# A change to a kernel

A Trainium2 kernel in raw Bass. Each change is traced through the code before it is run; then its result is given, and at the end why.

## The inputs

From the reference program:

~~~python
D_MODEL = 1024
BATCH = 1
SEQ = 512
DEPTH = 1
DEC_BATCH = 8
DEC_SEQ = 4
PAST_LEN = 4096
PAGE_SIZE = 128
N_HEADS_A = 4
D_A = D_MODEL
HEAD_DIM = D_A // N_HEADS_A
CHUNK = 64
D_B = D_MODEL
CONV_WIDTH = 3
N_KEYS = 128
N_EXPERTS = N_KEYS * N_KEYS
N_RHEADS = 8
D_KEY = 256
D_HALF = D_KEY // 2
TOPK = 16
TOKEN_BLOCK = 128
EPS = 1e-6
IN_COLS = 4 * D_A + 2 * N_HEADS_A + 3 * D_B + 2 * D_MODEL
kernel_name = "hybrid_mlstm_shortconv_peer_step"
_drawn_inputs = setup_inputs
def setup_inputs(seed: int = 0) -> dict:
    key = jax.random.key(seed)
    ks = jax.random.split(key, 24)
    f32 = jnp.float32
    nrm = lambda k, shp, sc: jax.random.normal(k, shp, f32) * sc
    return {
        "x_prompt": nrm(ks[0], (BATCH, SEQ, D_MODEL), 1.0),
        "x_sample": nrm(ks[1], (DEC_BATCH, DEC_SEQ, D_MODEL), 1.0),
        "state_mlstm_C": nrm(ks[2], (DEPTH, DEC_BATCH, N_HEADS_A, HEAD_DIM, HEAD_DIM), HEAD_DIM ** -0.5),
        "state_mlstm_n": nrm(ks[3], (DEPTH, DEC_BATCH, N_HEADS_A, HEAD_DIM), 0.1),
        "state_mlstm_m": nrm(ks[4], (DEPTH, DEC_BATCH, N_HEADS_A), 1.0),
        "state_conv": nrm(ks[5], (DEPTH, DEC_BATCH, CONV_WIDTH - 1, D_B), 1.0),
        "norm_mix": 1.0 + nrm(ks[6], (DEPTH, D_MODEL), 0.05),
        "w_in": nrm(ks[7], (DEPTH, D_MODEL, IN_COLS), D_MODEL ** -0.5),
        "b_if": jnp.concatenate([nrm(ks[8], (DEPTH, N_HEADS_A), 0.1),
                                 3.0 + nrm(ks[9], (DEPTH, N_HEADS_A), 0.5)], axis=-1),
        "head_norm": 1.0 + nrm(ks[10], (DEPTH, N_HEADS_A, HEAD_DIM), 0.05),
        "w_out_a": nrm(ks[11], (DEPTH, D_A, D_MODEL), D_A ** -0.5),
        "w_out_b": nrm(ks[12], (DEPTH, D_B, D_MODEL), D_B ** -0.5),
        "conv_w": nrm(ks[13], (DEPTH, CONV_WIDTH, D_B), CONV_WIDTH ** -0.5),
        "w_o": nrm(ks[14], (DEPTH, D_MODEL, D_MODEL), D_MODEL ** -0.5),
        "norm_ffn": 1.0 + nrm(ks[15], (DEPTH, D_MODEL), 0.05),
        "w_query": nrm(ks[16], (DEPTH, D_MODEL, N_RHEADS * D_KEY), D_MODEL ** -0.5),
        "sub_keys1": nrm(ks[17], (DEPTH, N_RHEADS, N_KEYS, D_HALF), D_HALF ** -0.5),
        "sub_keys2": nrm(ks[18], (DEPTH, N_RHEADS, N_KEYS, D_HALF), D_HALF ** -0.5),
        "expert_u": nrm(ks[19], (DEPTH, N_EXPERTS, D_MODEL), D_MODEL ** -0.5),
        "expert_v": nrm(ks[20], (DEPTH, N_EXPERTS, D_MODEL), N_RHEADS ** -0.5),
        "norm_final": 1.0 + nrm(ks[21], (D_MODEL,), 0.05),
    }
def setup_inputs(seed=0):
    import zlib
    import numpy as np
    out = dict(_drawn_inputs(seed))
    spreads = {}
    factors = {}
    for name, (base, spread) in spreads.items():
        noise = np.random.default_rng([zlib.crc32(name.encode()), seed]).standard_normal(out[name].shape)
        drawn = base * np.exp(spread * noise) if base else spread * noise
        out[name] = __import__('jax').numpy.asarray(drawn.astype(out[name].dtype))
    for name, factor in factors.items():
        out[name] = (out[name] * factor).astype(out[name].dtype)
    return out
~~~

## The kernel

This version passes the check below. Parts that the changes do not touch are left out, as marked.

~~~python
from contextlib import ExitStack
import concourse.bass as bass
from concourse import mybir
F32 = mybir.dt.float32
F32R = mybir.dt.float32r
BF16 = mybir.dt.bfloat16
U32 = mybir.dt.uint32
ALU = mybir.AluOpType
ACT = mybir.ActivationFunctionType
AX_X = mybir.AxisListType.X
P = 128
D = 1024
KT = D // P
SEQ = 512
NSEQ, DSEQ = 8, 4
NSAM = NSEQ * DSEQ
NTOK = SEQ + NSAM
ROW2 = 36
E_MAX = 1e38
HALF = NTOK // 2
H = 4
DH = D // H
HT = DH // P
SB = SEQ // P
NB = SB + 1
RH = 8
NKEY = 128
TOPK = 16
EPS = 1e-6
NEG = -3.0e38
CHUNKS = NKEY
RING = 4
T_Q, T_K, T_V, T_GB, T_GA, T_CONV = (KT * n for n in range(6))
T_WB, T_O, T_WA, T_WO, T_WQ = (T_CONV + KT * n for n in range(3, 8))
T_U = T_WQ + 2 * RH
T_VV = T_U + CHUNKS
T_END = T_VV + CHUNKS
AHEAD = RING - 1
NG = 128
NX = 32
ND = NTOK - NG - NX
B_START = (0, P, 2 * P, ND + NX, ND)
B_SIZE = (P, P, P, NG, NX)
B_GATHER, B_EXTRA = 3, 4
B_DENSE = (0, 1, 2)
ROUTED = (B_GATHER,) + B_DENSE + (B_EXTRA,)
SLOTS = RH * TOPK
FOLD = P // NX
XSLOTS = SLOTS // FOLD
DOTS = SLOTS + XSLOTS
FETCHES = 2 * DOTS
AREA = 64
CAND = AREA + 4 * (TOPK - 4)
UNIT = 4
GROUPS = 12
GTOK = ND // GROUPS
# ... lines 57 to 73 stand in the diff
LAST = 4
TURN_X2 = 100
FINISH = (B_GATHER, 0, B_EXTRA, 1, 2)
UNITS_PER_TILE = 2
assert ND % (GROUPS * PAIR) == 0 and PAIRS % (SPAN - 1) == 0 and U1 + PAIRS // (SPAN - 1) * SPAN < CHUNKS
assert NSEQ == UNITS_PER_TILE * RING and H * RING == 2 * KT and T_U % RING == 0 and T_L % RING == 0
def pair_of(t):
    g, r = divmod(t - U1, SPAN)
    n = g * (SPAN - 1) + r
    return n if g >= 0 and r < SPAN - 1 and n < PAIRS else None
def rows_of():
    n, out, last = ROUTE_DOTS * len(FETCH_TILES), {}, None
# ... lines 86 to 92 stand in the diff
        n += m
        if n == DOTS:
            last = t
    return out, last, n
def units_of():
    out, first, last = {}, 2 * KT + 3, 2 * KT * KT
    for n in range(H * NSEQ):
        out.setdefault(divmod(first + n * (last - first) // (H * NSEQ), KT), []).append(n)
    return out
OUTS = {
    "o_y": (NTOK, D), "o_cp": (H, P, HT, DH), "o_np": (P, H * HT), "o_mp": (H, 1),
    "o_convp": (P, KT, 2), "o_cs": (H * NSEQ, P, HT, DH), "o_ns": (P, H * HT, NSEQ),
    "o_ms": (H, NSEQ), "o_convs": (P, KT, NSEQ, 2),
}
def build(nc, x, urows, vrows, wtiles, wgate, keysT, c0T, n0T, m0, conv0, vecs, gfin, bif, outs):
    ctx = ExitStack()
    with ctx:
        def sem(name):
            return ctx.enter_context(nc.semaphore(name))
        A = KT * NTOK * 4
        base = (nc.sbuf_base + 63) // 64 * 64
        at = {"p": base}
        def put(name, shape, dt=F32, offset=None):
            size = 2 if dt is BF16 else 4
            for s in shape[1:]:
                size *= s
            if offset is None:
                offset = at["p"]
                at["p"] += (size + 31) // 32 * 32
            return nc.alloc_sbuf_tensor_at(name, list(shape), dt, offset=offset)
        w_raw = [put(f"w_raw{r}", [P, KT, P]) for r in range(RING)]
        w_hi = [put(f"w_hi{r}", [P, KT, P], F32R) for r in range(RING)]
        w_lo = [put(f"w_lo{r}", [P, KT, P], F32R) for r in range(RING)]
        ident = put("ident", [P, P])
        ones = put("ones", [P, P])
        causal = put("causal", [P, P])
        iota = put("iota", [P, P])
        iota16 = put("iota16", [P, TOPK])
        sel = put("sel", [ROW2, H, P], F32R)
        sam_mask = put("sam_mask", [NSAM, NSEQ, DSEQ])
        seq_mask = put("seq_mask", [NSAM, NSEQ])
        vec = put("vec", [P, 7, KT])
        G_MIX, G_HEAD, G_CONV, G_FFN, G_FINAL = 0, 1, 2, 5, 6
        bias_if = put("bias_if", [P, 1])
        m0_sb = put("m0_sb", [H, NSEQ])
        conv0_sb = put("conv0_sb", [P, KT, NSEQ, 2])
        convp_sb = put("convp_sb", [P, KT, 2])
        convs_sb = put("convs_sb", [P, KT, NSEQ, 2])
        n0_sb = put("n0_sb", [P, H * HT, NSEQ])
        np_sb = put("np_sb", [P, H * HT])
        ns_sb = put("ns_sb", [P, H * HT, NSEQ])
        a_col = put("a_col", [P, NB, H])
        dec_col = put("dec_col", [P, NB, H])
        eps_col = put("eps_col", [P, 1])
        ms_sb = put("ms_sb", [H, NSEQ])
        mp_sb = put("mp_sb", [H, 1])
        R0 = (at["p"] + 63) // 64 * 64
        R = [R0 + k * A for k in range(8)]
        T0 = R0 + 8 * A
        TSIZE = nc.sbuf_usable_end - T0
        L0 = R[7] + 2 * D * 4
# ... lines 154 to 164 left out
        assert 2 * SB * D * 4 + HT * DH * 4 <= 2 * A
# ... lines 166 to 175 left out
        gain_row = put("gain_row", [P, D], F32, R[1])
# ... lines 177 to 180 left out
        assert 4096 * (1 + NB) + 4096 <= 2 * A
# ... lines 182 to 195 left out
        HI_ROWS, LO_ROWS = slice(0, H), slice(32, ROW2)
# ... lines 197 to 209 left out
        assert 4352 + 5248 + STR * 2048 <= TSIZE and 2 * D * 4 + STR * 2048 <= A
# ... lines 211 to 215 left out
        ROWS = [slice(n * NSAM, (n + 1) * NSAM) for n in range(3)]
# ... lines 217 to 273 left out
        assert t1 <= e0 + 16384 and spare + 16384 <= E0 + 51200 and R[6] + 8192 + KT * NG * 4 <= R[3] + 51200 + GRING * 4096
# ... lines 275 to 284 left out
        assert e0 + 1024 <= nc.sbuf_usable_end, (e0 + 1024, nc.sbuf_usable_end)
        first, last = GROUPS % 2, (GROUPS - 1) % 2
        pa_at = E0 + first * NKEY * GTOK * 4
        PA = [put(f"pa{n}", [P, 2, ND], F32, pa_at + n * 2 * ND * 4) for n in range(2)]
        PG = [put(f"pg{n}", [P, GROUPS, GSET * GTOK], F32, (E0 + last * NKEY * GTOK * 4, spare)[n]) for n in range(2)]
        P_hi = [put(f"p_hi{n}", [P, 2, ND], F32R, pa_at + (4 + 2 * n) * ND * 4) for n in range(2)]
        assert 8 * ND <= NKEY * GTOK and GSET * ND <= NKEY * GTOK and spare + GSET * ND * 4 <= E0 + 51200
        assert TSIZE >= 15 * 1024, TSIZE
        A_dram = nc.dram_tensor("a_scratch", (CHUNKS // 2, P, 2, ND), F32).ap()
        G_dram = nc.dram_tensor("g_scratch", (GROUPS, P, NKEY, GTOK), F32).ap()
# ... lines 295 to 306 left out
        tile_done = sem("tile_done")
# ... lines 308 to 348 left out
        g_done, g_used = sem("gate_units_done"), sem("gate_units_used")
        g_stored = [sem(f"g_stored{n}") for n in range(2)]
        a_stored = [sem(f"a_stored{n}") for n in range(ARING)]
        pa_in = [sem(f"pa_in{n}") for n in range(2)]
        pg_in = [sem(f"pg_in{n}") for n in range(2)]
        p_made, p_hi_made, p_lo_made = sem("p_made"), sem("p_hi_made"), sem("p_lo_made")
        gain_in, x2_turned, x2_kept = sem("gain_loaded"), sem("x2_turned"), sem("x2_kept")
        down_done, extra_done, y_squared, y_summed = sem("down_done"), sem("extra_done"), sem("y_squared"), sem("y_summed")
        y_made, stored = sem("y_made"), sem("stored")
        def y_part(b, f):
            if b == B_GATHER:
                return y_tok[0:NG, f * D // 2:(f + 1) * D // 2]
            return bank(EXTRA_ACC[f] if b == B_EXTRA else ACC[b][f])[0:B_SIZE[b], :]
        def wait_lo(eng, t):
            if t < T_L:
                eng.wait_ge(lo_made, t + 1)
            else:
                eng.wait_ge(lo2_made, t - T_L + 1)
        block = ctx.enter_context(nc.Block())
        @block.sync
        def _(sp):
            sp.dma_start(vec[:, :, :], vecs).then_inc(vec_in, 16)
            def load_x(k):
                sp.dma_start(flat(X)[:, k, :], x[:, k, :]).then_inc(x_in[k], 16)
            def load_tile(group, r):
                sp.dma_start(w_raw[r][:, :, :], wtiles[group * RING + r]).then_inc(raw_in[r], 16)
            def load_tiles(first, last):
                with sp.Fori(first, last) as i:
                    for r in range(RING):
                        sp.wait_ge(lo_made, i * RING + (r - RING + 1))
                        load_tile(i, r)
            for k in range(KT // 2):
                load_x(k)
            load_tile(0, 0)
            for k in range(KT // 2, KT):
                load_x(k)
            for r in range(1, RING):
                load_tile(0, r)
            for dst, src in ((bias_if[:, :], bif), (m0_sb[:, :], m0),
                             (conv0_sb[:, :, :, :], conv0), (n0_sb[:, :, :], n0T)):
                sp.dma_start(dst, src).then_inc(consts_in, 16)
            sp.dma_start(wg_raw[:, :, :], wgate).then_inc(wg_in, 16)
            load_tiles(1, (T_GB + RING) // RING)
            def load_c0(n):
                sp.dma_start(c0_ring[n % STR][:, :, :], c0T[n]).then_inc(c0_in[n % STR], 16)
            units = units_of()
            for t in range(2 * KT):
                sp.wait_ge(lo_made, T_GB + t + 1)
                load_tile((T_GB + t) // RING + 1, t % RING)
                if t == 1:
                    sp.wait_ge(st_done, 2 * H)
                    sp.wait_ge(hsq_used, H)
                    sp.wait_ge(head_done, H)
                    for n in range(STR):
                        load_c0(n)
                for k in range(KT):
                    for n in units.get((t, k), ()):
                        sp.wait_ge(cn_made, n + 3)
                        sp.dma_start(outs["o_cs"][n], cn_ring[n % STR][:, :, :]).then_inc(cn_stored[n % STR], 16)
                        if n + STR < H * NSEQ:
                            load_c0(n + STR)
            load_tiles((T_CONV + RING) // RING, (T_WA + RING) // RING)
            sp.wait_ge(out_used, T_WA + 2)
            sp.dma_start(flat(X_again), x).then_inc(xa_in, 16)
            load_tiles((T_WA + RING) // RING, (T_WO + RING) // RING)
            sp.wait_ge(t_lo, KT * 3)
            sp.dma_start(keys_sb[:, :, :], keysT).then_inc(keys_in, 16)
            load_tiles((T_WO + RING) // RING, (T_L + RING) // RING)
# ... lines 417 to 449 stand in the diff
                ("o_ms", ms_sb[:, :], rows_made, 1), ("o_ns", ns_sb[:, :, :], sam_hn, 1),
                ("o_convp", convp_sb[:, :, :], t_lo, KT), ("o_convs", convs_sb[:, :, :, :], t_lo, KT),
            ):
                sp.wait_ge(ready, count)
                sp.dma_start(outs[name], src).then_inc(stored, 16)
                n_out += 1
            for n, b in enumerate(FINISH):
                rows = slice(B_START[b], B_START[b] + B_SIZE[b])
                for f in range(2):
                    cols = slice(f * D // 2, (f + 1) * D // 2)
                    sp.wait_ge(y_made, 2 * n + f + 1)
                    sp.dma_start(outs["o_y"][rows, cols], y_out[b][0:B_SIZE[b], cols]).then_inc(stored, 16)
                    n_out += 1
            sp.wait_ge(stored, 16 * n_out)
            for n in range(STR):
                sp.wait_ge(cn_stored[n], 16 + 16 * (H * NSEQ // STR))
            sp.wait_ge(cout_stored, 16 * H)
        @block.gpsimd
        def _(pool):
            pool.memset(ones[:, :], 1.0).then_inc(masks_step, 1)
            pool.memset(ident[:, :], 0.0).then_inc(masks_step, 1)
            pool.memset(causal[:, :], 1.0).then_inc(masks_step, 1)
            pool.memset(sel_f[:, :, :], 0.0).then_inc(masks_step, 1)
            pool.memset(sam_mask[:, :, :], 1.0).then_inc(masks_step, 1)
            pool.memset(seq_mask[:, :], 1.0).then_inc(masks_step, 1)
            pool.memset(eps_col[:, :], EPS).then_inc(masks_step, 1)
            pool.iota(iota[:, :], [[1, NKEY]], base=0, channel_multiplier=0,
                      allow_small_or_imprecise_dtypes=True).then_inc(masks_step, 1)
            pool.iota(iota16[:, :], [[1, TOPK]], base=0, channel_multiplier=0,
                      allow_small_or_imprecise_dtypes=True).then_inc(masks_step, 1)
            pool.wait_ge(masks_step, 9)
            pool.affine_select(out=ident[:, :], in_=ident[:, :], compare_op=ALU.not_equal, fill=1.0,
                               base=0, pattern=[[-1, P]], channel_multiplier=1).then_inc(masks_step, 1)
            pool.affine_select(out=causal[:, :], in_=causal[:, :], compare_op=ALU.is_ge, fill=0.0,
                               base=0, pattern=[[1, P]], channel_multiplier=-1).then_inc(masks_step, 1)
            pool.affine_select(out=sel_f[:, :, :], in_=sel_f[:, :, :], compare_op=ALU.not_equal, fill=1.0,
                               base=0, pattern=[[-1, H], [0, P]], channel_multiplier=1).then_inc(masks_step, 1)
            pool.affine_select(out=sam_mask[:, :, :], in_=sam_mask[:, :, :], compare_op=ALU.is_ge, fill=0.0,
                               base=0, pattern=[[DSEQ, NSEQ], [1, DSEQ]], channel_multiplier=-1).then_inc(masks_step, 1)
            pool.affine_select(out=seq_mask[:, :], in_=seq_mask[:, :], compare_op=ALU.is_ge, fill=0.0,
                               base=0, pattern=[[-DSEQ, NSEQ]], channel_multiplier=1).then_inc(masks_step, 1)
            pool.wait_ge(masks_step, 14)
            pool.affine_select(out=sam_mask[:, :, :], in_=sam_mask[:, :, :], compare_op=ALU.is_ge, fill=0.0,
                               base=0, pattern=[[-DSEQ, NSEQ], [0, DSEQ]], channel_multiplier=1).then_inc(masks_made, 1)
            pool.affine_select(out=seq_mask[:, :], in_=seq_mask[:, :], compare_op=ALU.is_ge, fill=0.0,
                               base=DSEQ - 1, pattern=[[DSEQ, NSEQ]], channel_multiplier=-1).then_inc(masks_made, 1)
            pool.affine_select(out=sel_f[:, :, :], in_=sel_f[:, :, :], compare_op=ALU.not_equal, fill=1.0,
                               base=-32, pattern=[[-1, H], [0, P]], channel_multiplier=1).then_inc(masks_made, 1)
            def low_part(i, r):
                pool.wait_ge(hi_made, i * RING + (r + 1))
                nc.gpsimd.tensor_tensor(w_lo[r % RING][:, :, :], w_raw[r % RING][:, :, :],
                                        w_hi[r % RING][:, :, :].bitcast(F32), ALU.subtract).then_inc(lo_made, 1)
            with pool.Fori(0, T_GB // RING) as i:
                for r in range(RING):
                    low_part(i, r)
            for r in range(AHEAD):
                low_part(0, T_GB + r)
            steps = [0]
            def step(ins):
                steps[0] += 1
# ... lines 510 to 537 left out
            low_part(0, T_GB + AHEAD)
            with pool.Fori(T_GB // RING + 1, T_U // RING) as i:
                for r in range(RING):
                    low_part(i, r)
# ... lines 542 to 551 left out
            for t in range(U1):
                low_part(0, T_U + t)
                if t in FETCH_TILES:
                    k = FETCH_TILES.index(t)
# ... lines 556 to 559 left out
            for n in range(ROUTE_DOTS * len(FETCH_TILES), FETCHES):
                fetch(n)
        @block.tensor
        def _(pe):
            def project(i, t, hi, lo, before=None, after=None):
# ... lines 565 to 567 left out
                for k in range(KT):
# ... lines 569 to 576 left out
                    if k == KT - 1:
                        mm.then_inc(tile_done, 1)
# ... lines 579 to 587 left out
            def sum_squares(base, out, part, order=range(KT)):
                for n, k in enumerate(order):
                    pe.wait_ge(sq_made, base + n + 1)
                    for a in range(2):
                        mm = nc.tensor.matmul(out[:, 512 * a:512 * a + HALF], ones[:, :], part(k)[:, a, :],
# ... lines 593 to 721 left out
            def state_unit(n):
                h, u = divmod(n, NSEQ)
# ... lines 724 to 784 left out
            pe.wait_ge(out_used, T_U + 2)
# ... lines 786 to 793 left out
            def gate_unit(n):
# ... lines 795 to 801 left out
                mm.then_inc(g_done, 1)
# ... lines 803 to 811 left out
            for c in range(CHUNKS):
                t = T_U + c
# ... lines 814 to 816 left out
                for k in range(KT):
# ... lines 818 to 821 left out
                    if k == KT - 1:
                        mm.then_inc(tile_done, 1)
                    if two is not None and k % 4 == 3:
                        gate_unit(2 * two + k // 4)
                if c in TURN_TILES:
                    turn_choice(TURN_TILES.index(c))
# ... lines 828 to 833 left out
            pe.wait_ge(g_used, GROUPS * UPG)
# ... lines 835 to 844 left out
            def down(c, b, f):
                r, s = (T_VV + c) % RING, c // 2 % 2
                tokens, cols = slice(B_START[b], B_START[b] + B_SIZE[b]), slice(KT // 2 * f, KT // 2 * (f + 1))
                for x_part, w in ((P_hi, w_hi), (P_hi, w_lo), (P_lo, w_hi)):
                    mm = nc.tensor.matmul(bank(ACC[b][f]), x_part[s][:, c % 2, tokens],
                                          w[r][:, cols, :].rearrange("p k f -> p (k f)"), start=False,
                                          stop=(c == CHUNKS - 1 and w is w_hi and x_part is P_lo), skip_group_check=True)
                return mm
            for c in range(CHUNKS - LAST):
                wait_lo(pe, T_VV + c)
                pe.wait_ge(p_lo_made, c // 2 + 1)
# ... lines 856 to 859 left out
            for b in B_DENSE:
                if b == 0:
                    for c in range(CHUNKS - LAST, CHUNKS):
                        wait_lo(pe, T_VV + c)
                        pe.wait_ge(p_lo_made, c // 2 + 1)
# ... lines 865 to 867 left out
                    pe.wait_ge(out_used, T_VV + 2)
# ... lines 869 to 874 left out
                else:
                    for f in range(2):
                        for c in range(CHUNKS - LAST, CHUNKS):
# ... lines 878 to 880 left out
        def _(act):
# ... lines 882 to 886 left out
            def weights_hi(i, t):
                r = t % RING
                act.wait_ge(raw_in[r], i * 16 + 16 * (t // RING + 1))
                if t >= RING or not isinstance(i, int):
                    act.wait_ge(tile_done, i * RING + (t - RING + 1))
                nc.scalar.activation(w_hi[r][:, :, :], w_raw[r][:, :, :], ACT.Copy).then_inc(hi_made, 1)
            def tile_phase(t0, n, step):
                with act.Fori(0, n // RING) as i:
                    for r in range(RING):
                        weights_hi(i, t0 + r + AHEAD)
                        step(i, t0, r)
            def wait_tile(i, t):
                act.wait_ge(tile_done, i * RING + (t + 1))
# ... lines 900 to 930 left out
            for t in range(T_Q, T_K):
                weights_hi(0, t + AHEAD)
# ... lines 933 to 936 left out
            for t in range(T_K, T_V):
                weights_hi(0, t + AHEAD)
# ... lines 939 to 954 left out
            with act.Fori(T_V // RING, 3 * KT // RING) as i:
                for r in range(RING):
                    weights_hi(i, AHEAD + r)
            for n in range(2 * NB):
                b, q = divmod(n, 2)
# ... lines 960 to 1000 left out
            for r in range(RING):
                weights_hi(0, T_GB + r + AHEAD)
# ... lines 1003 to 1018 left out
            with act.Fori(1, 2 * KT // RING) as i:
                for r in range(RING):
                    weights_hi(i, T_GB + r + AHEAD)
# ... lines 1022 to 1031 left out
            with act.Fori(0, 2) as i:
                for m in range(4):
                    for q in range(3):
                        t = 3 * m + q
                        weights_hi(3 * i, T_CONV + t + AHEAD)
# ... lines 1037 to 1083 left out
            for r in range(RING):
                weights_hi(0, T_WQ + r + AHEAD)
                step_query(0, T_WQ, r)
            with act.Fori(1, 2 * RH // RING) as i:
                for r in range(RING):
                    weights_hi(i, T_WQ + r + AHEAD)
                    step_query(i, T_WQ, r)
            keep_scores(0, 2 * RH - 1)
            def spread_indices(k):
                n = B_SIZE[ROUTED[k]]
                act.wait_ge(ind_made, k + 1)
                nc.scalar.activation(ind_x[0:n, :, :, :], small["indf"][0:n, :, :].unsqueeze(3)
                                     .broadcast_to([n, 2 * RH, TOPK, TOPK]), ACT.Copy).then_inc(ind_spread, 1)
            def softmax_exp(k):
                n = B_SIZE[ROUTED[k]]
                gate = row_gate[0:NG, :] if k == 0 else small[f"gate_{(k - 1) % 2}"][0:n, :, :]
                act.wait_ge(sm_arg, k + 1)
                nc.scalar.activation(gate, gate, ACT.Exp).then_inc(sm_exp, 1)
            def keep_unit(n):
                act.wait_ge(g_done, n + 1)
                g, col = n // UPG, UNIT * (n % UPG)
                if g >= 2 and col == 0:
                    act.wait_ge(g_stored[g % 2], 16 * (g // 2))
                nc.scalar.activation(G_st[g % 2][:, :, col:col + UNIT], bank(4 + n % 4).rearrange("p (q k) -> p k q", q=UNIT),
                                     ACT.Copy).then_inc(g_used, 1)
                if n % UPG == UPG - 1:
                    act.wait_ge(g_used, n + 1)
                    act.dma_start(G_dram[g], G_st[g % 2][:, :, :]).then_inc(g_stored[g % 2], 16)
            def gate_onehots(m):
                act.wait_ge(onehot_made, m + 1)
                for q in range(PAIR):
                    t = PAIR * m + q
                    ins = nc.scalar.activation(A1[m % OH][:, q, :], A1[m % OH][:, q, :], ACT.Copy, scale=gT[:, t:t + 1])
                    if q % UNIT == UNIT - 1:
                        ins.then_inc(onehot_gated, 1)
            def expert_act(c):
                t = T_U + c
                act.wait_ge(tile_done, t + 1)
                if c >= ARING:
                    act.wait_ge(a_stored[c % ARING], 16 * (c // ARING))
                nc.scalar.activation(A_ring[c % ARING][:, :], pair[t % 2][:, 0:ND], ACT.Gelu).then_inc(out_used, 1)
                act.wait_ge(out_used, t + 3)
                act.dma_start(A_dram[c // 2][:, c % 2, :], A_ring[c % ARING][:, :]).then_inc(a_stored[c % ARING], 16)
            def product_hi(i):
                act.wait_ge(p_made, i + 1)
                if i >= 2:
                    act.wait_ge(down_done, 2 * i - 2)
                nc.scalar.activation(P_hi[i % 2][:, :, :], PA[i % 2][:, :, :], ACT.Copy).then_inc(p_hi_made, 1)
            last_dot = rows_of()[1]
            for c in range(CHUNKS):
                two = pair_of(c)
                weights_hi(0, T_U + c + AHEAD)
                if c in SPREAD_TILES:
                    spread_indices(SPREAD_TILES.index(c))
                if c in EXP_TILES:
                    softmax_exp(EXP_TILES.index(c))
                if pair_of(c + 1) is not None:
                    gate_onehots(pair_of(c + 1))
                if c == last_dot + 2:
                    act.wait_ge(rows_used, DOTS)
                    nc.scalar.activation(row_act[:, :], row_act[:, :], ACT.Gelu)
# ... lines 1145 to 1151 stand in the diff
                    keep_unit(2 * two + 1)
            for c in range(CHUNKS):
                t = T_VV + c + AHEAD
                if t < T_END:
                    act.wait_ge(raw_in[t % RING], 16 * (t // RING + 1))
                    if c:
                        act.wait_ge(down_done, c)
                    else:
                        act.wait_ge(tile_done, T_VV)
                    nc.scalar.activation(w_hi[t % RING][:, :, :], w_raw[t % RING][:, :, :], ACT.Copy).then_inc(hi_made, 1)
                if c % 2 == 0 and c + 2 < CHUNKS:
                    product_hi(c // 2 + 1)
            for n, b in enumerate(FINISH):
                rows = slice(0, B_SIZE[b])
                for f in range(2):
                    if b == B_GATHER:
                        act.wait_ge(rows_used, FETCHES)
                    elif b == B_EXTRA:
                        act.wait_ge(extra_done, 1)
                    else:
                        act.wait_ge(down_done, CHUNKS - LAST + 2 * b + f + 1)
                    nc.scalar.activation(y_out[b][rows, f * D // 2:(f + 1) * D // 2], y_part(b, f), ACT.Square,
                                         accum_out=y_ss[rows, b, f:f + 1]).then_inc(y_squared, 1)
                act.wait_ge(y_summed, n + 1)
                nc.scalar.activation(y_rs[0:B_SIZE[b], b:b + 1], y_sum[0:B_SIZE[b], b:b + 1], ACT.Sqrt,
                                     bias=eps_col[0:B_SIZE[b], 0:1], scale=1.0 / D).then_inc(std_made, 1)
        @block.vector
        def _(dve):
            links = [0]
            def link(ins):
                links[0] += 1
                ins.then_inc(dve_chain, 1)
                dve.wait_ge(dve_chain, links[0])
            def inverse(base):
                dve.wait_ge(std_made, base // KT + 1)
                link(nc.vector.reciprocal(rs[:, :, :], rs[:, :, :]))
            def split_low(base, k):
                dve.wait_ge(hh_made, base + k + 1)
                nc.vector.tensor_tensor(H_lo[:, k, :, :], ht[k % 2][:, :, :], H_hi[:, k, :, :].bitcast(F32),
                                        ALU.subtract).then_inc(hl_made, 1)
            def split(src, gain, base, k):
                if k >= 2:
                    dve.wait_ge(hl_made, base + k - 1)
                nc.vector.scalar_tensor_tensor(out=ht[k % 2][:, :, :], in0=src[:, k, :, :], scalar=vec[:, gain, k:k + 1],
                                               in1=rs[:, :, :], op0=ALU.mult, op1=ALU.mult).then_inc(ht_made, 1)
                if k:
                    split_low(base, k - 1)
                if k == KT - 1:
                    split_low(base, k)
            dve.sem_inc(out_used, 2)
            dve.wait_ge(vec_in, 16)
            for k in range(KT):
                dve.wait_ge(xh_made, k + 1)
                nc.vector.scalar_tensor_tensor(out=XG_lo[:, k, :, :], in0=X[:, k, :, :], scalar=vec[:, G_MIX, k:k + 1],
                                               in1=XG_hi[:, k, :, :].bitcast(F32), op0=ALU.mult,
                                               op1=ALU.subtract).then_inc(xl_made, 1)
            inverse(0)
            for t in range(T_Q, T_K):
                dve.wait_ge(tile_done, t + 1)
                nc.vector.tensor_tensor(Q[:, t, :, :], pv[t % 2], rs[:, :, :], ALU.mult).then_inc(out_used, 1)
                for k in range(3 * (t - 1), min(KT, 3 * t)) if t else ():
# ... lines 1213 to 1223 left out
            F = slice(32, 32 + H)
            HS = slice(0, H)
# ... lines 1226 to 1271 left out
            def tile_phase(t0, n, step):
                with dve.Fori(0, n // RING) as i:
                    for r in range(RING):
                        dve.wait_ge(tile_done, i * RING + (t0 + r + 1))
# ... lines 1276 to 1286 left out
            for n in range(2 * NB):
                b, q = divmod(n, 2)
# ... lines 1289 to 1409 left out
            with dve.Fori(0, 2) as i:
                for m in range(4):
# ... lines 1412 to 1420 left out
                    dve.wait_ge(tile_done, i * 12 + (T_CONV + 3 * m + 2))
# ... lines 1422 to 1438 left out
                    dve.wait_ge(tile_done, i * 12 + (T_CONV + 3 * m + 3))
# ... lines 1440 to 1469 left out
            def first16(j):
                dve.wait_ge(sc_used, j + 3)
                for half in range(2):
                    c = slice(8 * half, 8 * half + 8)
# ... lines 1474 to 1498 left out
            def route(k):
# ... lines 1500 to 1518 left out
                for half in range(2):
                    c = slice(8 * half, 8 * half + 8)
# ... lines 1521 to 1551 left out
                for part in (8, 4, 2):
                    link(nc.vector.tensor_tensor(eq[0:n, :, 0:part, :], eq[0:n, :, 0:part, :], eq[0:n, :, part:2 * part, :],
# ... lines 1554 to 1563 left out
                heads_of = [slice(q * RH // FOLD, (q + 1) * RH // FOLD) for q in range(FOLD)]
# ... lines 1565 to 1571 left out
                link(nc.vector.reciprocal(zsum[0:n, :, 0], zsum[0:n, :, 0]))
                if b == B_EXTRA:
                    for q, hh in enumerate(heads_of):
                        nc.vector.tensor_tensor(folded(x_gate, q), gate[:, hh, :],
                                                zsum[0:n, hh, :].broadcast_to([n, RH // FOLD, TOPK]), ALU.mult)
                else:
                    ins = nc.vector.tensor_tensor(gate, gate, zsum[0:n, :, :].broadcast_to([n, RH, TOPK]), ALU.mult)
                    if b != B_GATHER:
                        ins.then_inc(choice_made, 1)
            def keep_choice(m):
                b = B_DENSE[m]
                n = B_SIZE[b]
                cols = slice(B_START[b], B_START[b] + n)
                dve.wait_ge(ct_done, m + 1)
                nc.vector.tensor_copy(i21T[:, 1, cols], bank(1)[:, 0:n])
                nc.vector.tensor_copy(i21T[:, 0, cols], bank(1)[:, P:P + n])
                nc.vector.tensor_copy(gT[:, cols], bank(1)[:, 2 * P:2 * P + n]).then_inc(ct_used, 1)
            def dot(n):
                g = erow[n % GRING]
                dve.wait_ge(rows_in[n % GRING], 16 * (n // GRING + 1))
                h, act_of = (h_tok, row_act[:, n:n + 1]) if n < SLOTS else (h_x, x_act[:, n - SLOTS:n - SLOTS + 1])
                nc.vector.tensor_tensor_reduce(out=g[:, :], in0=g[:, :], in1=h[:, :], scale=1.0, scalar=0.0, op0=ALU.mult,
                                               op1=ALU.add, accum_out=act_of).then_inc(rows_used, 1)
            def low_part(t):
                r = t % RING
                dve.wait_ge(hi_made, t + 1)
                nc.vector.tensor_tensor(w_lo[r][:, :, :], w_raw[r][:, :, :], w_hi[r][:, :, :].bitcast(F32),
                                        ALU.subtract).then_inc(lo2_made, 1)
            def onehots(m):
                if m >= OH:
                    dve.wait_ge(g_done, 2 * (m - OH) + 2)
                wide = [P, 2, PAIR, NKEY]
                nc.vector.tensor_tensor(O2A1[m % OH][:, :, :, :], iota[:, :].unsqueeze(1).unsqueeze(1).broadcast_to(wide),
                                        i21T[:, :, PAIR * m:PAIR * (m + 1)].unsqueeze(3).broadcast_to(wide),
                                        ALU.is_equal).then_inc(onehot_made, 1)
            route(0)
            for k in range(1, NB):
                route(k)
                if k >= 2:
                    keep_choice(k - 2)
                for n in range(ROUTE_DOTS * (k - 1), ROUTE_DOTS * k):
                    dot(n)
            dve.wait_ge(ct_used, 1 + len(B_DENSE))
            def begin_rows():
                dve.wait_ge(row_gelu, 1)
                dve.wait_ge(rows_used, DOTS)
                dve.wait_ge(x2_turned, 1)
                nc.vector.tensor_copy(y_tok[0:NG, 0:D // 2], bank(1)[0:NG, :])
                nc.vector.tensor_copy(y_tok[0:NG, D // 2:D], bank(3)[0:NG, :]).then_inc(x2_kept, 1)
                nc.vector.memset(y_x[:, :], 0.0)
                nc.vector.tensor_tensor(x_gate[:, :], x_gate[:, :], x_act[:, :], ALU.mult)
                link(nc.vector.tensor_tensor(row_gate[:, :], row_gate[:, :], row_act[:, :], ALU.mult))
            def add_row(n):
                if n == DOTS:
                    begin_rows()
                g, v = erow[n % GRING], n - DOTS
                y, weight = (y_tok, row_gate[:, v:v + 1]) if v < SLOTS else (y_x, x_gate[:, v - SLOTS:v - SLOTS + 1])
                dve.wait_ge(rows_in[n % GRING], 16 * (n // GRING + 1))
                dve.wait_ge(rows_used, n)
                nc.vector.scalar_tensor_tensor(out=y[:, :], in0=g[:, :], scalar=weight, in1=y[:, :], op0=ALU.mult,
                                               op1=ALU.add).then_inc(rows_used, 1)
# ... lines 1633 to 1639 stand in the diff
            def gated_lo(i):
                dve.wait_ge(p_hi_made, i + 1)
                nc.vector.tensor_tensor(P_lo[i % 2][:, :, :], PA[i % 2][:, :, :], P_hi[i % 2][:, :, :].bitcast(F32),
                                        ALU.subtract).then_inc(p_lo_made, 1)
            rows, _, early = rows_of()
            for t in range(U1 - AHEAD, CHUNKS):
                low_part(T_U + t + AHEAD)
                if pair_of(t + 2) is not None:
                    onehots(pair_of(t + 2))
                for n in range(*rows.get(t, (0, 0))):
                    if n < DOTS:
# ... lines 1651 to 1660 stand in the diff
                    low_part(T_VV + c + AHEAD)
                if c % 2 == 0 and c + 2 < CHUNKS:
                    gated(c // 2 + 1)
                while (n < FETCHES) and (n - early) * (CHUNKS - 4) < (c + 1) * (FETCHES - early):
                    add_row(n)
                    n += 1
                if c % 2 == 0 and c + 2 < CHUNKS:
                    gated_lo(c // 2 + 1)
            dve.wait_ge(gain_in, 16)
            for n, b in enumerate(FINISH):
                rows = slice(0, B_SIZE[b])
                dve.wait_ge(y_squared, 2 * n + 2)
                nc.vector.tensor_tensor(y_sum[rows, b:b + 1], y_ss[rows, b, 0:1], y_ss[rows, b, 1:2],
                                        ALU.add).then_inc(y_summed, 1)
                dve.wait_ge(std_made, 2 + n + 1)
                link(nc.vector.reciprocal(y_rs[rows, b:b + 1], y_rs[rows, b:b + 1]))
                for f in range(2):
                    cols = slice(f * D // 2, (f + 1) * D // 2)
                    nc.vector.scalar_tensor_tensor(out=y_out[b][rows, cols], in0=y_part(b, f), scalar=y_rs[rows, b:b + 1],
                                                   in1=gain_row[rows, cols], op0=ALU.mult, op1=ALU.mult).then_inc(y_made, 1)
def kernel(**inputs):
    import numpy as np
    import concourse.bacc as bacc
    from concourse.bass_utils import run_bass_kernel_spmd
    a = {k: np.asarray(v) for k, v in inputs.items()}
    def tiles(w):
        return w.reshape(KT, P, -1, P).transpose(2, 1, 0, 3)
    def by_feature(v):
        return v.reshape(-1, KT, P).transpose(2, 0, 1)
    w_in = a["w_in"][0]
    cols = np.cumsum([0, D, D, D, D, H, H, D, D, D, D, D])
    q, k, v, o, ig, fg, cb, cc, cx, ga, gb = (w_in[:, cols[n]:cols[n + 1]] for n in range(11))
    conv = np.stack([tiles(cc), tiles(cx), tiles(cb)], axis=1).reshape(3 * KT, P, KT, P)
    stream = np.concatenate([
        tiles(q), tiles(k), tiles(v), tiles(gb), tiles(ga), conv, tiles(a["w_out_b"][0]), tiles(o),
        tiles(a["w_out_a"][0]), tiles(a["w_o"][0]), tiles(a["w_query"][0]), tiles(a["expert_u"][0].T),
        a["expert_v"][0].reshape(CHUNKS, P, KT, P)])
    wgate = np.zeros((D, P), np.float32)
    wgate[:, 0:H] = ig
    wgate[:, 32:32 + H] = fg
    bif = np.zeros((P, 1), np.float32)
    bif[0:H, 0] = a["b_if"][0][:H]
    bif[32:32 + H, 0] = a["b_if"][0][H:]
    x = np.concatenate([a["x_prompt"].reshape(SEQ, D), a["x_sample"].reshape(NSAM, D)])
    keys = np.stack([a["sub_keys1"][0], a["sub_keys2"][0]], axis=1).reshape(2 * RH, NKEY, P)
    arrays = {
        "x": x.reshape(NTOK, KT, P).transpose(2, 1, 0),
        "urows": a["expert_u"][0],
        "vrows": a["expert_v"][0],
        "wtiles": stream,
        "wgate": tiles(wgate)[0],
        "keysT": keys.transpose(2, 0, 1),
        "c0T": a["state_mlstm_C"][0].transpose(1, 0, 3, 2).reshape(H * NSEQ, HT, P, DH).transpose(0, 2, 1, 3),
        "n0T": a["state_mlstm_n"][0].reshape(NSEQ, H * HT, P).transpose(2, 1, 0),
        "m0": a["state_mlstm_m"][0].T,
        "conv0": a["state_conv"][0].reshape(NSEQ, 2, KT, P).transpose(3, 2, 0, 1),
        "vecs": np.concatenate([by_feature(a["norm_mix"]), by_feature(a["head_norm"][0]), by_feature(a["conv_w"][0]),
                                by_feature(a["norm_ffn"]), by_feature(a["norm_final"])], axis=1),
        "gfin": np.broadcast_to(a["norm_final"].reshape(1, D), (P, D)),
        "bif": bif,
# ... lines 1721 to 1740 left out
~~~

## The check

Each version is built for the chip and then run in the instruction-level simulator with its race detector on. The run must end, and the outputs must be finite and agree with the reference within bounds. A version can fail by a data race, a semaphore race, a deadlock, NaN or inf, wrong values, a read of memory that it has not written, or a refusal by the build. The simulator fills memory that was never written with NaN and refuses most reads of bytes that still belong to an earlier tile.

## Change 1, to the kernel above

~~~diff
--- before.py
+++ after.py
@@ -57,17 +57,21 @@
 UPG = GTOK // UNIT
 PAIR = 2 * UNIT
 PAIRS = ND // PAIR
-U1 = 44
+U1 = 48
 SPAN = 5
 T_L = T_U + U1
-SPREAD_TILES = (3, 10, 18, 26, 34)
-EXP_TILES = (6, 13, 21, 29, 37)
-TURN_TILES = (17, 25, 33)
+SPREAD_TILES = (3, 10, 19, 27, 36)
+EXP_TILES = (6, 13, 22, 30, 39)
+TURN_TILES = (19, 28, 37)
 ROUTE_DOTS = 4
-FETCH_TILES = (9, 17, 25, 33)
+FETCH_TILES = (11, 20, 28, 37)
+G_TILES = (114, 115, 116, 117)
+A_TILES = (119, 121)
 GRING = 4
 ARING = 2
 GSET = 8
+GPARTS = GSET // 2
+assert len(G_TILES) == GPARTS
 OH = 3
 ACC = ((4, 5), (6, 7), (1, 3))
 EXTRA_ACC = (0, 2)
@@ -86,7 +90,7 @@
     for t in range(U1 - AHEAD, CHUNKS - 1):
         if last is not None and t < last + 3:
             continue
-        m = 1 if t % 4 == 0 else 2
+        m = 1 if t % 6 == 0 else 2
         if n < DOTS:
             m = min(m, DOTS - n)
         out[t] = (n, n + m)
@@ -417,33 +421,38 @@
             def load_late(t):
                 wait_lo(sp, t - RING)
                 sp.dma_start(w_raw[t % RING][:, :, :], wtiles[t]).then_inc(raw_in[t % RING], 16)
-            for t in range(T_L + RING, T_VV):
-                load_late(t)
             def load_a(i):
                 for c in (2 * i, 2 * i + 1):
                     sp.wait_ge(a_stored[c % ARING], 16 * (c // ARING + 1))
                 sp.dma_start(PA[i % 2][:, :, :], A_dram[i]).then_inc(pa_in[i % 2], 16)
-            def load_g(k):
-                sp.dma_start(PG[k % 2][:, :, :],
-                             G_dram[:, :, GSET * k:GSET * (k + 1), :].rearrange("g p c t -> p g (c t)")).then_inc(pg_in[k % 2], 16)
-            sp.wait_ge(g_stored[first], 16 * (GROUPS // 2))
-            for i in range(2):
-                load_a(i)
+            def load_g(k, part):
+                of = slice(part * GROUPS // GPARTS, (part + 1) * GROUPS // GPARTS)
+                sp.dma_start(PG[k % 2][:, of, :],
+                             G_dram[of, :, GSET * k:GSET * (k + 1), :].rearrange("g p c t -> p g (c t)")).then_inc(pg_in[k % 2], 16)
+            for t in range(T_L + RING, T_VV):
+                load_late(t)
+                if t - T_U in G_TILES:
+                    part = G_TILES.index(t - T_U)
+                    if part == 0:
+                        for n in range(2):
+                            sp.wait_ge(g_stored[n], 16 * ((GROUPS + 1 - n) // 2))
+                    load_g(0, part)
+                if t - T_U in A_TILES:
+                    load_a(A_TILES.index(t - T_U))
+            for i in range(CHUNKS // 2):
                 load_late(T_VV + 2 * i)
-                if i == 0:
-                    sp.wait_ge(g_stored[last], 16 * ((GROUPS + 1) // 2))
-                    load_g(0)
+                if i >= 2:
+                    sp.wait_ge(p_lo_made, i - 1)
+                    load_a(i)
                 load_late(T_VV + 2 * i + 1)
-            for i in range(2, CHUNKS // 2):
-                load_late(T_VV + 2 * i)
-                sp.wait_ge(p_lo_made, i - 1)
-                load_a(i)
-                load_late(T_VV + 2 * i + 1)
-                if 2 * i % GSET == GSET - 2 and 2 * i + 2 < CHUNKS:
-                    sp.wait_ge(p_made, i + 1 - GSET // 2)
-                    load_g(2 * i // GSET + 1)
-            sp.wait_ge(tile_done, T_VV)
-            sp.dma_start(gain_row[:, :], gfin).then_inc(gain_in, 16)
+                k, part = divmod(i - 1, GPARTS)
+                if k >= 0 and (k + 1) * GSET < CHUNKS:
+                    if k and part == 0:
+                        sp.wait_ge(p_made, k * GSET // 2)
+                    load_g(k + 1, part)
+                if i == 2:
+                    sp.wait_ge(tile_done, T_VV)
+                    sp.dma_start(gain_row[:, :], gfin).then_inc(gain_in, 16)
             n_out = 0
             for name, src, ready, count in (
                 ("o_np", np_sb[:, :], cout_made, 2 * H), ("o_mp", mp_sb[:, :], rows_made, 1),
@@ -1145,7 +1154,7 @@
                     nc.scalar.activation(x_act[:, :], x_act[:, :], ACT.Gelu).then_inc(row_gelu, 1)
                 if two is not None:
                     keep_unit(2 * two)
-                if c == CHUNKS - 1:
+                if c == CHUNKS - 3:
                     product_hi(0)
                 expert_act(c)
                 if two is not None:
@@ -1633,7 +1642,7 @@
             def gated(i):
                 k, j = divmod(2 * i, GSET)
                 dve.wait_ge(pa_in[i % 2], 16 * (i // 2 + 1))
-                dve.wait_ge(pg_in[k % 2], 16 * (k // 2 + 1))
+                dve.wait_ge(pg_in[k % 2], 16 * GPARTS * (k // 2 + 1))
                 by_group = PA[i % 2][:, :, :].rearrange("p q (g t) -> p q g t", g=GROUPS)
                 gates = PG[k % 2][:, :, j * GTOK:(j + 2) * GTOK].rearrange("p g (q t) -> p q g t", q=2)
                 nc.vector.tensor_tensor(by_group, by_group, gates, ALU.mult).then_inc(p_made, 1)
@@ -1651,10 +1660,11 @@
                         dot(n)
                     else:
                         add_row(n)
+                if t == CHUNKS - 4:
+                    gated(0)
                 if t == CHUNKS - 2:
-                    gated(0)
-            dve.wait_ge(g_done, 2 * PAIRS)
-            gated_lo(0)
+                    dve.wait_ge(g_done, 2 * PAIRS)
+                    gated_lo(0)
             n = early
             for c in range(CHUNKS):
                 if c + AHEAD < CHUNKS:
~~~

### Trace

1. Hunks in order.
 - Constants: `U1` 44→48, so `T_L` moves. `SPREAD_TILES`, `EXP_TILES`, `TURN_TILES` and `FETCH_TILES` shift. `G_TILES`, `A_TILES` and `GPARTS` = 4 are new.
 - `rows_of`: one dot when `t % 6 == 0` (was 4).
 - sync: `load_a(0..1)` and `load_g(0, part)` move into the U-tile loop. `load_g` becomes four DMAs, `pg_in` grows by 64 per set, later sets are spread one part per `i`, and the `gain_row` load moves to `i == 2`.
 - ACT: `product_hi(0)` moves from c=127 to c=125.
 - DVE: the `pg_in` wait is times `GPARTS`, `gated(0)` moves to t=124, and the `g_done` wait plus `gated_lo(0)` moves to t=126.

2. Numbers. T_U = 112, T_L = 160, T_VV = 240, ND = 384, GROUPS = 12, PAIRS = 48, DOTS = 160, FETCHES = 320. The build assert gives 48 + 12*5 = 108 < 128, and T_L % 4 = 0. The last pair, 47, has g=11, r=3, so it falls at tile 106.

3. Does the moved low-part split still count? Pool makes tiles up to T_U+47, so `lo_made` ends at 160. `load_tiles(..., (T_L + RING) // RING)` has i up to 40, and its last wait is 40*4+0 = 160, which is met. `load_late(164)` waits for `lo2_made` >= 1, and DVE starts at t=45 with tile T_U+48. The counts join exactly.

4. Can the new routing tiles deadlock?
 - `fetch` 0..3 at Pool tile 11 feeds dots 0..3, which follow `route(1)` (ACT c=10 and 13).
 - `route(2)` uses ACT c=19 and 22. `keep_choice(0)` needs PE turn 0 at c=19, fed by `route(1)`.
 - Fetches 4..7 at Pool tile 20 need dots 0..3 to free the four `erow` slots; those depend on nothing past c=13.
 - `route(3)` uses c=27 and 30 and needs dots 4..7 (fetched at 20). Turn 1 at c=28 needs `route(2)`. Fetches 8..11 at tile 28 need dots 4..7.
 - `route(4)` uses c=36 and 39 and needs dots 8..11. Turn 2 at c=37 needs `route(3)`; fetches 12..15 at 37 need dots 8..11.
 - Every dependency points to an earlier tile, so no cycle. The bodies of `turn_choice` and `fetch` are left out.

5. Row counts. From t=45 with n=16: tiles 45..47 give 6 dots, then 11 per six tiles over 48..119 give 132 (n=154). Tile 120 gives 1, 121 and 122 give 2 each, 123 gives 1, so n=160 and `last`=123. Tiles 124 and 125 are skipped; t=126 is a multiple of 6 and gives `add_row(160)`. `early` = 161. In the V loop, at c=123 the bound is 124*159, so all 159 remaining rows finish. ACT runs the Gelus at c=125 after `rows_used` >= 160, reached at DVE t=123.

6. Is the new start a cycle between ACT and DVE?
 - DVE t=124: `low_part(T_U+127)` needs ACT c=124, then `gated(0)` needs only DMAs.
 - ACT c=125: `weights_hi(T_VV)` needs raw tile 240, whose load waits on DVE t=121. The Gelus and `product_hi(0)` follow, needing p_made >= 1 from DVE t=124.
 - DVE t=126: `low_part(T_VV+1)` needs ACT c=126, `begin_rows` needs `row_gelu` from c=125, and `gated_lo(0)` needs `p_hi_made` from c=125.
 - ACT 126 and 127 wait on nothing from DVE t=126. The chain only moves forward.

7. Do the early loads overwrite gate staging still being stored? At tile 114 sync waits `g_stored[0]` and `g_stored[1]` for 16*((13)//2)=96 and 16*(12//2)=96: six stores each, all twelve groups. The last store issues at ACT c=106, whose weights sync has already loaded. PG[0] uses the `last`=1 half and PA with P_hi the `first`=0 half: 8*384*4 = 12288 of 16384 bytes. `load_a(0)` and `load_a(1)` at 119 and 121 come after those waits on the same engine and wait for `a_stored` of chunks 0..3. Both halves are free when written.

8. Is a partial PG set ever read? Each part covers three groups, and the slices 0:3, 3:6, 6:9, 9:12 cover all 12. `pg_in` is awaited at 64*(k//2+1), the full total of the four parts. The Trainium skill's page on DMA warns that DMAs sharing a semaphore can meet an intermediate count; here the total is needed. The next set of the same parity is issued only after p_made says the current set was consumed, so it cannot fill the count.

9. Is PG overwritten too early? `load_g(k + 1, ...)` starts at i=4k+1. It replaces set k-1, used by `gated` 4k-4..4k-1, and `sp.wait_ge(p_made, k * GSET // 2)` is 4k. For k=1 that is p_made >= 4 before set 2 replaces set 0. The last, k=14, loads set 15 at i=57..60. Does it arrive without a cycle? `gated(4k+4)` runs at DVE c=8k+6, after `low_part(T_VV+8k+9)`. Sync at i=4k+4 needs lo of tile 8k+5 and p_lo_made >= 4k+3, both met before that. It closes.

10. Set 1 goes to `spare` at i=1, earlier than before and without a p_made wait. Could something live sit there? Sync has already passed all `g_stored`, which implies g_used and g_done for every unit, so one-hot tiles would be finished; routing scratch is finished before tile 48. The layout of `spare` is left out, so no remaining occupant can be shown.

11. `gated_lo(0)` moves earlier: does P_lo cover one-hot memory? The wait `g_done` >= 96 moved along with it, and PE reaches that at tile 106. PA reuse still holds: `load_a(i)` waits p_lo_made >= i-1, after `gated_lo(i-2)`.

12. `gain_row` at R[1] is now loaded at i=2, keeping `tile_done` >= 240. Deadlock? PE tile 239 needs lo of 239 (DVE t=124) and ACT c=125; neither needs tile T_VV+6, so sync proceeds. Overwrite? All 240 streamed tiles have been read by then, and dots are finished because ACT c=125 waited for them. Matmuls between the U and V loops (835-844) are left out; if they read R[1] the load would race, but the retained `tile_done` wait suggests R[1] holds the expert input. `gain_in` still reaches 16 before use.

13. Weighing: every printed count agrees, and no cycle appears. The riskiest access is the early `gain_row` write, closed by `sp.wait_ge(tile_done, T_VV)` as far as printed lines show; next is PG[1] at `spare`, behind the `g_stored` waits. The forecast is a pass, with a possible race in unseen layout as the remaining doubt.

Verdict before the run: it passes the check (chance of passing: 79 in 100).

### Result

The version passed the check. It also gave the right result on a Trainium2 chip.

## Why change 1 passed

A near version deadlocked:

~~~text
DeadlockException: Deadlock detected!
simulate(): machine quiescent with 17 timeline(s) still parked — deadlock:
  The program has branches, so an instruction said to be still to come may never run.
  Core 0: DVE is stuck at I-21418 (EventSemaphore, just before kernel.py:1680): gain_loaded (Sem232) is 0 and must be >= 16. Nothing found on this core adds to it.
  Core 0: ACT is stuck at I-17540 (Activation, kernel.py:1182): y_summed (Sem238) is 0 and must be >= 1. DVE I-21419 (TensorTensor, kernel.py:1680) would add 1, but comes 1 instruction after I-21418, where DVE is stuck; 4 more instructions would
~~~

From that version to this one:

~~~diff
--- before.py
+++ after.py
@@ -58,10 +58,10 @@
 PAIR = 2 * UNIT
 PAIRS = ND // PAIR
-U1 = 44
+U1 = 48
 SPAN = 5
 T_L = T_U + U1
-SPREAD_TILES = (3, 10, 18, 26, 34)
-EXP_TILES = (6, 13, 21, 29, 37)
-TURN_TILES = (17, 25, 33)
+SPREAD_TILES = (3, 10, 19, 27, 36)
+EXP_TILES = (6, 13, 22, 30, 39)
+TURN_TILES = (19, 28, 37)
 ROUTE_DOTS = 4
 FETCH_TILES = (11, 20, 28, 37)
@@ -88,8 +88,8 @@
 def rows_of():
     n, out, last = ROUTE_DOTS * len(FETCH_TILES), {}, None
-    for t in range(U1 - 1, CHUNKS - 1):
+    for t in range(U1 - AHEAD, CHUNKS - 1):
         if last is not None and t < last + 3:
             continue
-        m = 1 if t % 4 == 0 and t < U1 + PAIRS // (SPAN - 1) * SPAN else 2
+        m = 1 if t % 6 == 0 else 2
         if n < DOTS:
             m = min(m, DOTS - n)
@@ -451,4 +451,7 @@
                         sp.wait_ge(p_made, k * GSET // 2)
                     load_g(k + 1, part)
+                if i == 2:
+                    sp.wait_ge(tile_done, T_VV)
+                    sp.dma_start(gain_row[:, :], gfin).then_inc(gain_in, 16)
             n_out = 0
             for name, src, ready, count in (
@@ -1650,7 +1653,7 @@
             rows, _, early = rows_of()
             for t in range(U1 - AHEAD, CHUNKS):
+                low_part(T_U + t + AHEAD)
                 if pair_of(t + 2) is not None:
                     onehots(pair_of(t + 2))
-                low_part(T_U + t + AHEAD)
                 for n in range(*rows.get(t, (0, 0))):
                     if n < DOTS:
~~~

The easiest break was the move of the `gain_row` load. Change 1 removes `sp.wait_ge(tile_done, T_VV)` and the load after the old loop, and writes both again under `if i == 2:`. Its line `sp.dma_start(gain_row[:, :], gfin).then_inc(gain_in, 16)` is the only printed increment of `gain_in`, which DVE awaits once with `dve.wait_ge(gain_in, 16)`. The rule, from the code and the message: a wait for a value above what the semaphore holds is met only if an increment exists.

The near version lacks exactly those lines in the sync loop. Its message agrees: DVE is stuck at I-21418 because `gain_loaded` is 0 and "Nothing found on this core adds to it". ACT waits on `y_summed`, which DVE I-21419 would raise one instruction later, so ACT is a follower.

The placement is also sound. At `i == 2` sync has issued weights only up to T_VV+5, and tile 239 needs none after T_VV, so the `tile_done` wait of 240 is met. The other new counts agree: four parts of 16 give the 64 that `16 * GPARTS * (k // 2 + 1)` awaits, and both gate stores reach 96 before the first `load_g`. The other hunks between the two versions do not touch `gain_in`.

The trace in hindsight. The forecast was right. Step 12 decided it: it places the load at `i == 2`, shows that the `tile_done` wait ends, and says `gain_in` "still reaches 16 before use". Step 13 then ranks this access only as a possible race; the near run shows its other risk, a missing producer.

Recounted: T_L = 160, last pair at tile 106, `last` = 123, `early` = 161, 159 remaining rows, 12288 of 16384 bytes, set 15 at i = 57..60.

Steps 4, 10 and 12 rest partly on left-out lines: `turn_choice` and `fetch`, the layout of `spare`, and who uses R[1]. The race-checked pass settles those doubts for the simulator. The right result on the chip is one observation of it there.

To carry over. When a load is moved out of a loop's tail into the loop, confirm that its increment still exists exactly once for the later wait. Then check that the wait kept in front of it can be met at the new trip, using only tiles already issued by then.
